# A change to a kernel

A Trainium2 kernel in Tile. Each change is traced through the code before it is run; then its result is given, and at the end why.

## The inputs

From the reference program:

~~~python
D_MODEL = 2048
BATCH = 1
SEQ = 512
DEPTH = 1
N_HEADS = 8
N_KV_HEADS = 2
HEAD_DIM = 128
ATTN_WIDTH = N_HEADS * HEAD_DIM
KV_WIDTH = N_KV_HEADS * HEAD_DIM
Q_BLOCK = 128
ROPE_THETA = 10000.0
ROPE_PAIRS = HEAD_DIM // 4
GRID_W = 64
LRU_WIDTH = D_MODEL // 2
LRU_BLOCKS = 8
LRU_BW = LRU_WIDTH // LRU_BLOCKS
LRU_C = 8.0
CONV_W = 4
CONV_PAD = (2, 1)
MIX_WIDTH = ATTN_WIDTH + LRU_WIDTH
IN_WIDTH = ATTN_WIDTH + 2 * KV_WIDTH + ATTN_WIDTH + 2 * LRU_WIDTH
SPLITS = (ATTN_WIDTH,
          ATTN_WIDTH + KV_WIDTH,
          ATTN_WIDTH + 2 * KV_WIDTH,
          2 * ATTN_WIDTH + 2 * KV_WIDTH,
          2 * ATTN_WIDTH + 2 * KV_WIDTH + LRU_WIDTH)
EPS = 1e-6
kernel_name = "hymba_griffin_axialrope_hybrid_block"
_drawn_inputs = setup_inputs
def setup_inputs(seed: int = 0) -> dict:
    key = jax.random.key(seed)
    ks = jax.random.split(key, 16)
    f32 = jnp.float32
    x = jax.random.normal(ks[0], (BATCH, SEQ, D_MODEL), f32)
    norm_w = 1.0 + 0.02 * jax.random.normal(ks[1], (D_MODEL,), f32)
    w_in = jax.random.normal(ks[2], (D_MODEL, IN_WIDTH), f32) * D_MODEL ** -0.5
    q_norm_w = 1.0 + 0.02 * jax.random.normal(ks[3], (HEAD_DIM,), f32)
    k_norm_w = 1.0 + 0.02 * jax.random.normal(ks[4], (HEAD_DIM,), f32)
    conv_w = jax.random.normal(ks[5], (CONV_W, 1, LRU_WIDTH), f32) * CONV_W ** -0.5
    conv_b = 0.01 * jax.random.normal(ks[6], (LRU_WIDTH,), f32)
    lru_wa = jax.random.normal(ks[7], (2, LRU_BLOCKS, LRU_BW, LRU_BW), f32) * LRU_BW ** -0.5
    lru_ba = 0.01 * jax.random.normal(ks[8], (2, LRU_WIDTH), f32)
    lru_wx = jax.random.normal(ks[9], (2, LRU_BLOCKS, LRU_BW, LRU_BW), f32) * LRU_BW ** -0.5
    lru_bx = 0.01 * jax.random.normal(ks[10], (2, LRU_WIDTH), f32)
    u = jax.random.uniform(ks[11], (2, LRU_WIDTH), f32, minval=0.9, maxval=0.999)
    a0 = u ** (1.0 / LRU_C)
    lru_lambda = jnp.log(a0) - jnp.log1p(-a0)
    attn_norm_w = 1.0 + 0.02 * jax.random.normal(ks[12], (ATTN_WIDTH,), f32)
    lru_norm_w = 1.0 + 0.02 * jax.random.normal(ks[13], (LRU_WIDTH,), f32)
    w_out = jax.random.normal(ks[14], (MIX_WIDTH, D_MODEL), f32) * MIX_WIDTH ** -0.5
    return {"x": x, "norm_w": norm_w, "w_in": w_in, "q_norm_w": q_norm_w, "k_norm_w": k_norm_w,
            "conv_w": conv_w, "conv_b": conv_b, "lru_wa": lru_wa, "lru_ba": lru_ba,
            "lru_wx": lru_wx, "lru_bx": lru_bx, "lru_lambda": lru_lambda,
            "attn_norm_w": attn_norm_w, "lru_norm_w": lru_norm_w, "w_out": w_out}
def setup_inputs(seed=0):
    import zlib
    import numpy as np
    out = dict(_drawn_inputs(seed))
    spreads = {}
    factors = {'norm_w': 3.044,
     'q_norm_w': 7.885,
     'k_norm_w': 7.817,
     'lru_ba': 54.462,
     'lru_bx': 42.226,
     'attn_norm_w': 31.492,
     'lru_norm_w': 29.702,
     'conv_b': 3.218}
    for name, (base, spread) in spreads.items():
        noise = np.random.default_rng([zlib.crc32(name.encode()), seed]).standard_normal(out[name].shape)
        drawn = base * np.exp(spread * noise) if base else spread * noise
        out[name] = __import__('jax').numpy.asarray(drawn.astype(out[name].dtype))
    for name, factor in factors.items():
        out[name] = (out[name] * factor).astype(out[name].dtype)
    return out
~~~

## The kernel

This version passes the check below. Parts that the changes do not touch are left out, as marked.

~~~python
from contextlib import ExitStack
import numpy as np
import concourse.bass as bass
import concourse.tile as tile
from concourse import mybir
from concourse._compat import with_exitstack
from concourse.masks import make_identity
F32 = mybir.dt.float32
F32R = mybir.dt.float32r
AF = mybir.ActivationFunctionType
ALU = mybir.AluOpType
AX = mybir.AxisListType
P = 128
SEQ = 512
DM = 2048
KT = DM // P
NT = SEQ // P
HD = 128
NH = 8
NKV = 2
G = NH // NKV
NB = 8
EPS = 1e-6
GRID_W = 64
ROPE_PAIRS = HD // 4
ROPE_THETA = 10000.0
LRU_K2, LRU_B4 = 12, 9
ATT_K2, ATT_B4 = 9, 9
AHEAD = 600
WARM, WARM2 = 13, 6
STEPS = 2
H = 256
C_Q, C_K, C_GA, C_XR, C_GL = 0, 1024, 1536, 2560, 3584
R_CW, R_CB, R_BA, R_BX, R_LAM, R_AN, R_LN, R_END = 0, 32, 40, 56, 72, 88, 96, 104
@with_exitstack
def hybrid_kernel(
    ctx: ExitStack,
    tc: tile.TileContext,
    x: bass.AP,
    norm_w: bass.AP,
    w_in: bass.AP,
    q_norm_w: bass.AP,
    k_norm_w: bass.AP,
    conv_w: bass.AP,
    conv_b: bass.AP,
    lru_wa: bass.AP,
    lru_ba: bass.AP,
    lru_wx: bass.AP,
    lru_bx: bass.AP,
    lru_lambda: bass.AP,
    attn_norm_w: bass.AP,
    lru_norm_w: bass.AP,
    w_out: bass.AP,
    rope: bass.AP,
    out: bass.AP,
):
    nc = tc.nc
    xf = x.rearrange("b s d -> (b s) d")
    of = out.rearrange("b s d -> (b s) d")
    pools, order = {}, {"left": [], "right": []}
    def opened(name, side):
        pools[name] = tc.alloc_tile_pool(name=name, bufs=1, side=side, reuse_waits="tile")
        order[side].append(name)
        return pools[name]
    def closed(*names):
        for name in names:
            for side in order.values():
                if side and side[-1] == name:
                    side.pop()
                    pools.pop(name).release()
    cp = opened("cp", "left")
    opened("wr", "left")
    opened("xw", "left")
    hring = opened("hq", "right").ring(8 * 2048, name="hring")
    aring = pools["hq"].ring(8 * 2048, name="aring")
    opened("lru", "right")
    ps = ctx.enter_context(tc.tile_pool(name="ps", bufs=4, space=bass.MemoryType.PSUM))
    cnt = [0]
    def nm(s):
        cnt[0] += 1
        return f"{s}_{cnt[0]}"
    def x2():
        return pools["xw"].tile([P, SEQ], F32R, tag="x2", bufs=32, name=nm("x2"))
    def work():
        return ("lru", LRU_K2, LRU_B4) if "lru" in pools else ("att", ATT_K2, ATT_B4)
    def k2(dt=F32, shape=(P, SEQ)):
        pool, n, _ = work()
        return pools[pool].tile(list(shape), dt, tag="k2", bufs=n, name=nm("k2"))
    def b4(dt=F32, shape=(P, 2, SEQ)):
        pool, _, n = work()
        return pools[pool].tile(list(shape), dt, tag="b4", bufs=n, name=nm("b4"))
    def ev():
        for pool, n in (("lru", 4), ("qkv", 8), ("fin", 4)):
            if pool in pools:
                return pools[pool].tile([P, SEQ], F32, tag="ev", bufs=n, name=nm("ev"))
    def pj():
        return ps.tile([P, SEQ], F32, tag="pj", name=nm("pj"))
    def mm():
        return ps.tile([P, SEQ], F32, tag="mm", name=nm("mm"))
    def const(shape, name, dt=F32):
        return cp.tile(list(shape), dt, tag=name, name=name)
    def f(ap):
        return ap.bitcast(F32)
    def mm3(acc, lh, ll, rh, rl, start, stop):
        nc.tensor.matmul(acc, lh, rh, start=start, stop=False)
        nc.tensor.matmul(acc, lh, rl, start=False, stop=False)
        nc.tensor.matmul(acc, ll, rh, start=False, stop=stop)
    ident = const([P, P], "ident")
    make_identity(nc, ident)
    ones = const([P, P], "ones")
    nc.gpsimd.memset(ones, 1.0)
    nhalf = const([P, 48], "nhalf")
    nc.gpsimd.memset(nhalf, -0.5)
    nw_st = const([KT, P], "nw_st")
    vec_st = const([R_END, P], "vec_st")
    def vec_load():
        for lo, src in (
            (R_CW, conv_w.rearrange("t o (n p) -> (t o n) p", p=P)),
            (R_CB, conv_b.rearrange("(n p) -> n p", p=P)),
# ... lines 120 to 124 left out
        ):
            nc.sync.dma_start(vec_st[lo : lo + src.shape[0], :], src)
    nw = const([P, KT], "nw")
    vec = const([P, R_END], "vec")
    def columns(dst, src):
        n = src.shape[0]
        pt = mm()
        nc.tensor.transpose(pt[:, :n], src, ident[:n, :n])
        with tc.high_priority():
            nc.vector.tensor_copy(dst, pt[:, :n])
    def v1(r):
        return vec[:, r : r + 1]
    def wraw(w, r0, c0, nk=1, queue=nc.sync):
        raw = pools["wr"].tile([P, 2, SEQ], F32, tag="wr", bufs=3, name=nm("wr"))
        src = w[r0 : r0 + 2 * P, c0 : c0 + SEQ].rearrange("(k p) e -> p k e", p=P)
        for k in range(nk):
            ks = slice(k * 2 // nk, (k + 1) * 2 // nk)
            queue.dma_start(raw[:, ks, :], src[:, ks, :])
            yield raw
    turn_of = [0]
    def wsplit(raw, k):
        turn_of[0] += k
        pool = pools["wx" if "wx" in pools and turn_of[0] % 2 else "xw"]
        hi = pool.tile([P, SEQ], F32R, tag="wh", bufs=4, name=nm("wh"))
        lo = pool.tile([P, SEQ], F32R, tag="wl", bufs=4, name=nm("wl"))
        nc.scalar.copy(hi, raw[:, k, :])
        nc.vector.tensor_sub(lo, raw[:, k, :], f(hi))
        return hi, lo
    def wload(w, r0, c0):
        with tc.high_priority(AHEAD):
            (raw,) = wraw(w, r0, c0)
            return [wsplit(raw, k) for k in range(2)]
    xh, xl = [None] * KT, [None] * KT
    ssq = const([P, NT, KT // 2], "ssq")
    def xload(c, nk=1):
        xc = b4(shape=(P, NT, 2 * P))
        for k in range(nk):
            ks = slice(k * 2 * P // nk, (k + 1) * 2 * P // nk)
            cs = slice(c * 2 * P + ks.start, c * 2 * P + ks.stop)
            nc.sync.dma_start(xc[:, :, ks], xf[:, cs].rearrange("(t p) d -> p t d", p=P))
            yield xc
    def xturn(xc, kk):
        pt = mm()
        for t in range(NT):
            ks = slice(kk % 2 * P, (kk % 2 + 1) * P)
            nc.tensor.transpose(pt[:, t * P : (t + 1) * P], xc[:, t, ks], ident)
        xh[kk], xl[kk] = x2(), x2()
        nc.scalar.activation(xh[kk], pt, AF.Identity, scale=nw[:, kk : kk + 1])
        nc.vector.scalar_tensor_tensor(
            xl[kk], pt, nw[:, kk : kk + 1], f(xh[kk]), op0=ALU.mult, op1=ALU.subtract
        )
    def xsquare(xc, c):
        for t in range(NT):
            nc.vector.scalar_tensor_tensor(
                xc[:, t, :], xc[:, t, :], 1.0, xc[:, t, :], op0=ALU.mult, op1=ALU.mult,
                accum_out=ssq[:, t, c : c + 1],
            )
    def xchunk(c):
        with tc.high_priority(AHEAD):
            (xc,) = xload(c)
        yield
        with tc.high_priority(AHEAD):
            for k in range(2):
                xturn(xc, 2 * c + k)
        xsquare(xc, c)
        yield
    def rsqrt_mean(dst, src, n, width):
        nc.gpsimd.tensor_scalar(dst, src, 1.0 / n, EPS, op0=ALU.mult, op1=ALU.add)
        nc.gpsimd.tensor_tensor(dst, dst, nhalf[:, :width], op=ALU.pow)
    rstd = const([P, NT], "rstd")
    rbc = const([P, SEQ], "rbc")
    def rows(dst, col, dg):
        for t in range(NT):
            nc.vector.tensor_scalar(dg[:, t, :], ident, col[:, t : t + 1], None, op0=ALU.mult)
        pb = mm()
        nc.tensor.matmul(pb, ones, dg.rearrange("p t q -> p (t q)"), start=True, stop=True)
        nc.vector.tensor_copy(dst, pb)
    def xstats():
        s = const([P, NT], "xsum")
        nc.vector.reduce_sum(s, ssq, axis=AX.X)
        rsqrt_mean(rstd, s, DM, NT)
        rows(rbc, rstd, k2(shape=(P, NT, P)))
    def proj_feat(c0, acc, first=None, given={}):
        acc += [pj() for _ in range(4)]
        for c in range(KT // 2):
            if c == 0 and first:
                for k, (wh, wl) in enumerate(first):
                    for j, (w, x_) in enumerate(((wh, xh), (wl, xh), (wh, xl))):
                        for e in range(4):
                            nc.tensor.matmul(
                                acc[e], w[:, e * P : (e + 1) * P], x_[k],
                                start=k == 0 and j == 0, stop=False,
                            )
                            if (j, e) in ((1, 1), (2, 3)):
                                yield c, 2 * k + j - 1
                        if (k, j) == (0, 0):
                            yield None
                continue
            ws = given[c] if c in given else wload(w_in, c * 2 * P, c0)
            for e in range(4):
                es = slice(e * P, (e + 1) * P)
                for k, (wh, wl) in enumerate(ws):
                    kk = 2 * c + k
                    mm3(acc[e], wh[:, es], wl[:, es], xh[kk], xl[kk], kk == 0, kk == KT - 1)
                yield c, e
    def tok_block(acc, w, r0, c0, lh, ll, nk):
        acc += [pj() for _ in range(NT)]
        for c in range(nk // 2):
            ws = wload(w, r0 + c * 2 * P, c0)
            for t in range(NT):
# ... lines 235 to 238 left out
                yield c, t
    def proj_tok(c0, acc):
        yield from tok_block(acc, w_in, 0, c0, xh, xl, KT)
    def weave(fill, chain):
        for n in chain:
            for _ in range(n):
                next(fill, None)
    def drain(fill):
        for _ in fill:
            pass
    c1 = const([P, 2 * NB], "c1")
    c2 = const([P, 2 * NB], "c2")
    def lru_consts():
        lam = vec[:, R_LAM : R_LAM + 2 * NB]
        w = 2 * NB
        a, y, s, s2, acc = (const([P, w], f"lc{j}") for j in range(5))
        nc.vector.tensor_scalar(a, lam, -1.0, None, op0=ALU.mult)
        nc.vector.tensor_tensor(a, a, lam, op=ALU.max)
        nc.scalar.activation(y, a, AF.Exp, scale=-1.0)
        nc.vector.tensor_scalar(s, y, 2.0, None, op0=ALU.add)
        nc.vector.reciprocal(s, s)
        nc.vector.tensor_mul(s, s, y)
        nc.vector.tensor_mul(s2, s, s)
        nc.vector.tensor_scalar(acc, s2, 1.0 / 17, 1.0 / 15, op0=ALU.mult, op1=ALU.add)
        for j in (13, 11, 9, 7, 5, 3, 1):
            nc.vector.tensor_mul(acc, acc, s2)
            nc.vector.tensor_scalar(acc, acc, 1.0 / j, None, op0=ALU.add)
        nc.vector.tensor_mul(acc, acc, s)
        nc.vector.tensor_scalar(a, lam, -1.0, 0.0, op0=ALU.mult, op1=ALU.max)
        nc.vector.scalar_tensor_tensor(a, acc, 2.0, a, op0=ALU.mult, op1=ALU.add)
        nc.vector.tensor_scalar(c1, a, -8.0, None, op0=ALU.mult)
        nc.vector.tensor_scalar(c2, a, -4.0, None, op0=ALU.mult)
    hp, ap_ = [None] * (NB // 2), [None] * (NH // 2)
    sums = {}
    def evac_bc(acc):
        res = []
        with tc.high_priority():
            for a in acc:
                e = ev()
                nc.vector.tensor_mul(e, a, rbc)
                res.append(e)
        return res
    def lru_half(half, acc):
        grs = []
        for n in range(4 * half, 4 * half + 4):
            gr = k2(shape=(P, 4, P))
            with tc.high_priority(AHEAD):
                nc.sync.dma_start(gr[:, 0:2, :], lru_wa[:, n].rearrange("d c e -> c d e"))
                nc.sync.dma_start(gr[:, 2:4, :], lru_wx[:, n].rearrange("d c e -> c d e"))
            grs.append(gr)
        xrs = evac_bc(acc)
        for b in range(0, 4, 2):
            bs = slice(b, b + 2)
            steps = ((6, 4, 8, 4), (10, 5, 8, 5))[half][bs]
            yield from lru_pair(4 * half + b, xrs[bs], grs[bs], steps, 99 if half and b else 0)
    def lru_pair(n0, xrs, grs, steps, rest):
        xcs, cs, rs, is_, ths = [], [], [], [], []
# ... lines 296 to 344 left out
        for b, n in enumerate((n0, n0 + 1)):
# ... lines 346 to 353 left out
            if b == 0:
                hp[n // 2] = hring.tile([P, 2, SEQ], F32, name=nm("hs"))
            nc.vector.tensor_add(hp[n // 2][:, b, :], i[:, 0, :], i[:, 1, :])
    def lru_squares():
        hsum = pools["rot"].tile([P, 2, SEQ], F32, tag="hsum", name="hsum")
        nc.scalar.activation(hsum, hp[0], AF.Square)
        for pair in hp[1:]:
            yield 2
            sq = pools["rot"].tile([P, 2, SEQ], F32, tag="hsq", bufs=1, name=nm("hsq"))
            nc.scalar.activation(sq, pair, AF.Square)
            nc.vector.tensor_add(hsum, hsum, sq)
        sums["l"] = [hsum[:, k, :] for k in range(2)]
    def rope_consts():
        rq, rk = (pools["rope"].tile([P, NT, 2, HD], F32, name=n, tag=n) for n in ("rq", "rk"))
        for dst, src, sc in ((rk, k_norm_w, 1.0), (rq, q_norm_w, HD**-0.5)):
            nc.sync.dma_start(dst, rope.rearrange("(t p) c d -> p t c d", p=P))
            wb = k2(shape=(P, 2, HD))
            nc.sync.dma_start(wb[:, 0, :], src[None, :].broadcast_to([P, HD]))
            if sc != 1.0:
                nc.vector.tensor_scalar(wb[:, 0, :], wb[:, 0, :], sc, None, op0=ALU.mult)
            nc.vector.tensor_copy(
                wb[:, 1, :].rearrange("p (a s d) -> p a s d", s=2, d=32),
                wb[:, 0, :].rearrange("p (a s d) -> p a s d", s=2, d=32)[:, :, ::-1, :],
            )
            for t in range(NT):
                nc.vector.tensor_mul(dst[:, t], dst[:, t], wb)
        return rq, rk
    def evac_tok(acc, tile_of):
        res = []
        with tc.high_priority():
            for t in range(NT):
                e = tile_of()
                nc.scalar.activation(e, acc[t], AF.Identity, scale=rstd[:, t : t + 1])
                res.append(e)
        return res
    def norm_rope(es, nh, tab):
        es = [e[:, : nh * HD].rearrange("p (h d) -> p h d", d=HD) for e in es]
        rs = []
        for e in es:
            r = pools["rot"].tile([P, nh], F32, tag=f"rr{nh}", bufs=NT, name=nm("rr"))
            for h in range(nh):
                sq = pools["rot"].tile([P, HD], F32, tag="sh", bufs=1, name=nm("sh"))
                nc.scalar.activation(sq, e[:, h, :], AF.Square, accum_out=r[:, h : h + 1])
            rsqrt_mean(r, r, HD, nh)
            rs.append(r)
        for t, (e, r) in enumerate(zip(es, rs)):
            sq = pools["rot"].tile([P, nh, HD], F32, tag="sq", bufs=2, name=nm("sq"))
            nc.vector.tensor_mul(e, e, r[:, :, None].broadcast_to([P, nh, HD]))
            for s in range(2):
                nc.vector.tensor_mul(
                    sq.rearrange("p h (a s d) -> p h a s d", s=2, d=32)[:, :, :, s, :],
                    e.rearrange("p h (a s d) -> p h a s d", s=2, d=32)[:, :, :, 1 - s, :],
                    tab[:, t, 1, :].rearrange("p (a s d) -> p a s d", s=2, d=32)[:, None, :, s, :]
                    .broadcast_to([P, nh, 2, 32]),
                )
            nc.vector.tensor_mul(e, e, tab[:, t, 0, :][:, None, :].broadcast_to([P, nh, HD]))
            nc.vector.tensor_add(e, e, sq)
        return es
# ... lines 412 to 414 left out
    def turn(rot, h):
        pt = mm()
        for t in range(NT):
            nc.tensor.transpose(pt[:, t * P : (t + 1) * P], rot[t][:, h, :], ident)
        return pt
    def split_ps(pt, hi, lo):
        nc.scalar.copy(hi, pt)
        nc.vector.tensor_sub(lo, pt, f(hi))
    def kv(es):
# ... lines 424 to 426 left out
        for t in range(NT):
            vv = es[t][:, NKV * HD :]
            vt = pools["qkv"].tile([P, 2, NKV * HD], F32R, tag="v", bufs=NT, name=nm("v"))
# ... lines 430 to 433 left out
        for h in range(NKV):
            yield (16, 4)[h]
            kt = pools["qkv"].tile([P, 2, SEQ], F32R, tag="kt", bufs=NKV, name=nm("kt"))
# ... lines 437 to 440 left out
        rows(gbc, r, pools["rope"].tile([P, NT, P], F32, tag="kv", bufs=NT, name=nm("kv")))
    def turned(rot, h):
        q = b4(F32R)
        split_ps(turn(rot, h), q[:, 0, :], q[:, 1, :])
        return q[:, 0, :], q[:, 1, :]
    def weights(q, g, t):
# ... lines 447 to 450 left out
        mx = pools["att"].tile([P, 1], F32, tag="mx", bufs=6, name=nm("mx"))
        nc.vector.tensor_reduce(mx, sc, axis=AX.X, op=ALU.max, negate=True)
        p = k2()
        sm = pools["att"].tile([P, 1], F32, tag="sm", bufs=6, name=nm("sm"))
# ... lines 455 to 458 left out
    def turn_weights(p, t, pth, ptl):
        tt = slice(t % 2 * P, (t % 2 + 1) * P)
        pt = mm()
        for s in range(NT):
            nc.tensor.transpose(pt[:, s * P : (s + 1) * P], p[:, s * P : (s + 1) * P], ident)
        p3 = pt.rearrange("p (s q) -> p s q", q=P)
        nc.scalar.copy(pth[:, :, tt], p3)
        nc.vector.tensor_sub(ptl[:, :, tt], p3, f(pth[:, :, tt]))
    def values(h, half, pth, ptl):
# ... lines 468 to 471 left out
        if half == 0 and h % 2 == 0:
            ap_[h // 2] = aring.tile([P, 2, SEQ], F32, name=nm("av"))
        av, asum = ap_[h // 2][:, h % 2, :], sums["a"]
        to = slice(half * 2 * P, (half + 1) * 2 * P)
        nc.vector.tensor_copy(av[:, to], o)
        if half == 1:
            if h == 0:
                nc.scalar.activation(asum, av, AF.Square)
            else:
                sq = k2()
                nc.scalar.activation(sq, av, AF.Square)
                nc.gpsimd.tensor_add(asum, asum, sq)
    def attention(rots):
        qs, ps_, pts = {h: turned(rots[0], h) for h in range(2)}, {}, {}
        yield 13
        last = NH * NT
        for i in range(last + 3):
            h, t = divmod(i, NT)
            if i < last:
                ps_[i] = weights(qs[h], h // G, t)
                if t == 0 and h + 2 < NH:
                    qs[h + 2] = turned(rots[(h + 2) // G], (h + 2) % G)
            j = i - 2
            if 0 <= j < last:
                h, t = divmod(j, NT)
                if t % 2 == 0:
                    pts[j // 2] = b4(F32R, (P, NT, 2 * P)), b4(F32R, (P, NT, 2 * P))
                turn_weights(ps_.pop(j), t, *pts[j // 2])
            j = i - 3
            if j >= 0 and j % 2 == 1:
                values(j // NT, j // 2 % 2, *pts.pop(j // 2))
            yield STEPS
    def gate(gs, pairs, row, sig):
        for e, g in enumerate(gs):
            if e == 0 or sig is not k2:
                ss = [sig() for _ in gs] if sig is k2 else [sig()]
                for s, src in zip(ss, gs if sig is k2 else [g]):
                    nc.scalar.activation(s, src, AF.Sigmoid)
            s = ss[e] if sig is k2 else ss[0]
            yield 4
            dst = pairs[e // 2][:, e % 2, :]
            nc.vector.scalar_tensor_tensor(g, g, v1(row + e), s, op0=ALU.mult, op1=ALU.mult)
            nc.vector.tensor_mul(dst, dst, g)
    def fin_s(shape=(P, SEQ)):
        return pools["fin"].tile(list(shape), F32, tag="s", bufs=2, name=nm("s"))
    def group_rstd(src, name, n):
        pr = mm()
        for t in range(NT):
            for k, part in enumerate(src):
                nc.tensor.matmul(
                    pr[:, t : t + 1], part[:, t * P : (t + 1) * P], ones[:, 0:1],
                    start=k == 0, stop=k == len(src) - 1,
                )
        r = const([P, NT], name)
        nc.vector.tensor_copy(r, pr[:, :NT])
        rsqrt_mean(r, r, n, NT)
        return r
    gbc = const([P, SEQ], "gbc")
    def normed(pair):
        nc.vector.tensor_mul(pair, pair, gbc[:, None, :].broadcast_to([P, 2, SEQ]))
    P1, Q6, Q5, Q7, P2, Q3, Q4 = (0, 0), (5, 5), (4, 3), (3, 4), (2, 2), (6, 1), (1, 6)
    def halves(t):
        return t.rearrange("p k (j e) -> p (k j) e", e=H)
    def combine(src, op):
        res = pools["fin"].tile([P, 4, H], F32, tag="t4", bufs=2, name=nm("t4"))
        a = nc.vector.tensor_tensor
        if op == ALU.add:
            a(res[:, 0:2], src[:, 1:3], src[:, 0:1].broadcast_to([P, 2, H]), op=op)
            a(res[:, 2], res[:, 0], src[:, 2], op=op)
            a(res[:, 3], res[:, 2], src[:, 3], op=op)
        else:
            a(res[:, 0:2], src[:, 0:1].broadcast_to([P, 2, H]), src[:, 1:3], op=op)
            a(res[:, 2], src[:, 1], res[:, 1], op=op)
            a(res[:, 3], src[:, 3], res[:, 2], op=op)
        return res
    def seven(src, op, hi, lo):
        src = halves(src)
        res = combine(src, op)
        for to, part in ((slice(0, 3), src[:, 1:4]), (slice(3, 7), res)):
            nc.scalar.copy(hi[:, to], part)
            nc.vector.tensor_sub(lo[:, to], part, f(hi[:, to]))
    def four(src, hi, lo):
        src = halves(src)
        nc.scalar.copy(hi, src)
        nc.vector.tensor_sub(lo, src, f(hi))
    def kept(pool, n=7):
        return [pool.tile([P, n, H], F32R, tag=t, bufs=1, name=t) for t in (nm("mh"), nm("ml"))]
    def wkept(n):
        i = turn_of[0] % 3
        turn_of[0] += 1
        pool = pools["out" if i else "fin"]
        return [
            pool.tile([P, 7, H], F32R, tag=f"{t}{i}", bufs=1, name=nm(t))[:, :n]
            for t in ("wh", "wl")
        ]
    def outputs(work):
        for c in range(DM // SEQ):
            xt, comb = (
                pools["out"].tile([P, NT, SEQ], F32, tag=t, bufs=1, name=nm(t)) for t in ("xt", "cb")
            )
            cs = slice(c * SEQ, (c + 1) * SEQ)
            rows_ = [slice(t * P, (t + 1) * P) for t in range(NT)]
            for t in range(NT):
                nc.sync.dma_start(xt[:, t], xf[rows_[t], cs])
            acc = {k: pj().rearrange("p (s e) -> p s e", e=H) for k in (P1, Q6, Q5, Q7)}
            own = [mm() for _ in range(NT)]
            fresh = set(acc) | set(range(NT))
            def mult(k, s, ah, al, a, bh, bl, b_, last):
                ts_ = slice(s * P, (s + 1) * P)
                if k in acc:
                    dst, bank = acc[k][:, s, :], k
                else:
                    bank = s if k == Q4 else 2 + s
                    dst = own[bank][:, H:] if k in (P2, Q4) else own[bank][:, :H]
                for lh, rh in ((ah, bh), (ah, bl), (al, bh)):
                    nc.tensor.matmul(
                        dst, lh[:, a, ts_], rh[:, b_, :], start=bank in fresh,
                        stop=last and s == 1 and rh is bh and lh is al, skip_group_check=True,
                    )
                    fresh.discard(bank)
            end = c == DM // SEQ - 1
            lasts = [pj()[:, :H], own[1][:, H:]] if end else []
            def whole(t, ah, al, bh, bl, last):
                ts_ = slice(t % 2 * P, (t % 2 + 1) * P)
                for half in range(2 if t == 1 and end else 1):
                    for k in range(2):
                        a, w = 2 * k + t // 2, slice(2 * k, 2 * k + 2)
                        dst = own[t].rearrange("p (j e) -> p j e", e=H)
                        if t == 1 and end:
                            dst, w = lasts[half], 2 * k + half
                        for j, (lh, rh) in enumerate(((ah, bh), (ah, bl), (al, bh))):
                            new = t == 1 and end and half == 0 and k == 0 and j == 0 and not last
                            nc.tensor.matmul(
                                dst, lh[:, a, ts_], rh[:, w], start=new,
                                stop=last and k == 1 and j == 2, skip_group_check=True,
                            )
            for i, (r0, A) in enumerate(mixed):
                with tc.high_priority(AHEAD):
                    (raw,) = wraw(w_out, r0, c * SEQ)
                    if i < 6:
                        bh, bl = wkept(7)
                        seven(raw, ALU.add, bh, bl)
                    else:
                        bh, bl = wkept(4)
                        four(raw, bh, bl)
                if c == 0:
                    next(work, None)
                    A = mixed[i][1]
                ah, al = A
                if i < 6:
                    for k in (P1, Q6, Q5, Q7, P2, Q3, Q4):
                        for s in range(2):
                            mult(k, s, ah, al, k[0], bh, bl, k[1], i == 5 and k in (P1, Q6, Q5, Q7))
                else:
                    for t in (2, 3, 0, 1):
                        whole(t, ah, al, bh, bl, i == 7)
                if i == 5:
                    with tc.high_priority(AHEAD):
                        def blk(i, j):
                            return comb[:, 2 * i : 2 * i + 2, j * H : (j + 1) * H]
                        v2 = fin_s((P, 2, H))
                        nc.scalar.copy(blk(1, 1), acc[P1])
                        nc.vector.tensor_sub(v2, acc[Q6], blk(1, 1))
                        nc.vector.tensor_add(blk(1, 0), acc[Q5], v2)
                        nc.vector.tensor_add(blk(0, 0), acc[Q7], blk(1, 0))
                        nc.vector.scalar_tensor_tensor(
                            blk(0, 1), acc[Q7], -1.0, v2, op0=ALU.mult, op1=ALU.subtract
                        )
                        nc.vector.tensor_add(xt, xt, comb)
            with tc.high_priority(AHEAD):
                parts = [(t, 0, SEQ, own[t]) for t in (2, 3, 0, 1)]
                if end:
                    parts[3:] = [(1, j * H, (j + 1) * H, lasts[j]) for j in range(2)]
                for t, e0, e1, src in parts:
                    nc.vector.tensor_add(xt[:, t, e0:e1], src, xt[:, t, e0:e1])
                    nc.sync.dma_start(
                        of[rows_[t], cs.start + e0 : cs.start + e1], xt[:, t, e0:e1]
                    )
    ctx.enter_context(tc.manual_schedule(engines={mybir.EngineType.PE}))
    a1, a2, a3, a4, a5 = [], [], [], [], []
    warm, wv = mm(), ones.bitcast(mybir.dt.bfloat16)
    def busy(n):
        for _ in range(n):
            nc.tensor.matmul(warm[:, : 2 * P], wv[:, :P], wv, start=True, stop=True)
    opened("rope", "left")
    busy(WARM)
    s1 = ExitStack()
    s1.enter_context(tc.manual_schedule(engines={mybir.EngineType.SP}))
    s2 = ExitStack()
    s2.enter_context(
        tc.manual_schedule(engines={mybir.EngineType.Activation, mybir.EngineType.DVE})
    )
    given = {}
    with tc.high_priority():
        xs, ws = xload(0, 2), wraw(w_in, 0, C_XR, 2, nc.scalar)
        xc, raw = next(xs), next(ws)
        nc.scalar.dma_start(nw_st, norm_w.rearrange("(k p) -> k p", p=P))
        next(xs), next(ws)
        table = const([P, 1], "table")
        nc.scalar.activation(table, ones[:, :1], AF.Exp)
        columns(nw, nw_st)
        first = [wsplit(raw, 0)]
        xturn(xc, 0)
        busy(WARM2)
    chunks = [xchunk(c) for c in range(1, KT // 2)]
    loads, turns = iter(chunks), iter(chunks)
    for step in proj_feat(C_XR, a1, first, given):
        if step is None:
            with tc.high_priority():
                first.append(wsplit(raw, 1))
                xturn(xc, 1)
            xsquare(xc, 0)
            next(next(loads), None)
            given[1] = wload(w_in, 2 * P, C_XR)
            continue
        c, e = step
        if (e == 0 or e == 2) and c:
            next(next(loads, iter(())), None)
        if (e, c) == (2, 0) or (e == 1 and c) or (e, c) in ((3, 1), (3, 2)):
            next(next(turns, iter(())), None)
        if (c, e) == (1, 2):
            given[2] = wload(w_in, 4 * P, C_XR)
# ... lines 694 to 697 left out
            columns(vec, vec_st)
        if (c, e) == (KT // 2 - 1, 0):
            with tc.high_priority():
                xstats()
    s1.close()
    lru_consts()
    fill = proj_feat(C_XR + SEQ, a2)
    weave(fill, lru_half(0, a1))
    drain(fill)
    rq, rk = rope_consts()
    kvs = []
    def kv_proj():
        yield from proj_tok(C_K, a3)
        kvs.extend(
            evac_tok(
                a3, lambda: pools["rope"].tile([P, SEQ], F32, tag="kv", bufs=NT, name=nm("kv"))
            )
        )
    weave(kv_proj(), lru_half(1, a2))
    closed("lru")
    opened("rot", "left")
    opened("qkv", "right")
    rots = []
    def q_proj(c0, acc):
        yield from proj_tok(c0, acc)
        rots.append(norm_rope(evac_tok(acc, ev), G, rq))
    def both():
        yield from q_proj(C_Q, a4)
        yield from q_proj(C_Q + SEQ, a5)
    fill = both()
    weave(fill, kv(kvs))
    drain(fill)
    closed("rot", "rope", "wx")
    sums["a"] = pools["qkv"].tile([P, SEQ], F32, tag="asum", name="asum")
    opened("att", "right")
    late = []
    def gates():
        todo = iter(())
        for n, (c0, row) in enumerate(((C_GL, R_LN), (C_GL + SEQ, R_LN + 4), (C_GA, R_AN))):
            acc, wait = [], 0
            for k, _ in enumerate(proj_feat(c0, acc)):
                if n == 0 and k >= 16 and k % 4 == 0:
                    normed(hp[k // 4 - 4])
                if wait == 0:
                    wait = next(todo, 99)
                wait -= 1
                yield
            if n < 2:
                todo = gate(evac_bc(acc), hp[2 * n : 2 * n + 2], row, k2)
            else:
                late.extend(evac_bc(acc))
    fill = gates()
    weave(fill, attention(rots))
    for _ in range(6):
        next(fill)
    r = group_rstd([sums["a"]], "r_a", NH * HD)
    closed("att", "qkv")
    opened("fin", "right")
    for _ in range(3):
        next(fill)
    rows(gbc, r, fin_s((P, NT, P)))
    mixed = [[(NH + 2 * q) * P, None] for q in range(4)] + [[2 * q * P, None] for q in range(4)]
    def build(i, pair, where, n=7):
        mixed[i][1] = hi, lo = where(n)
        if n == 7:
            seven(pair, ALU.subtract, hi, lo)
        else:
            four(pair, hi, lo)
    for q in range(4):
        for _ in range(2):
            next(fill, None)
        build(q, hp[q], lambda n: kept(pools["fin"]))
    drain(fill)
    def later():
        for pair in ap_[:2]:
            normed(pair)
        yield 6
        todo = gate(late, ap_[:2], R_AN, fin_s)
        for _ in range(3):
            yield next(todo)
        build(4, ap_[0], lambda n: [hring.tile([P, n, H], F32R, name=nm(t)) for t in ("mh", "ml")])
        yield from todo
        for pair in ap_[2:]:
            normed(pair)
    acc = []
    fill = proj_feat(C_GA + SEQ, acc)
    weave(fill, later())
    drain(fill)
    gs = evac_bc(acc)
    closed("xw")
    opened("out", "left")
    def last_gates():
        yield
        build(5, ap_[1], lambda n: kept(pools["out"]))
        yield
        todo = gate(gs, ap_[2:], R_AN + 4, fin_s)
        for _ in range(3):
            next(todo)
        yield
        build(6, ap_[2], lambda n: kept(pools["out"], n), 4)
        drain(todo)
        yield
        build(7, ap_[3], lambda n: kept(pools["out"], n), 4)
        yield
    outputs(last_gates())
    closed("out", "wr", "cp")
    closed("fin", "hq")
def _rope_table():
    s = np.arange(SEQ)
    row = (s // GRID_W).astype(np.float32)
    col = (s % GRID_W).astype(np.float32)
    ex = -np.arange(ROPE_PAIRS, dtype=np.float32) / np.float32(ROPE_PAIRS)
    inv = np.power(np.float32(ROPE_THETA), ex).astype(np.float32)
    ar, ac = row[:, None] * inv[None, :], col[:, None] * inv[None, :]
    cos = [np.cos(ar), np.cos(ar), np.cos(ac), np.cos(ac)]
    sin = [-np.sin(ar), np.sin(ar), -np.sin(ac), np.sin(ac)]
    return np.stack([np.concatenate(cos, 1), np.concatenate(sin, 1)], 1).astype(np.float32)
_INS = [
    "x", "norm_w", "w_in", "q_norm_w", "k_norm_w", "conv_w", "conv_b", "lru_wa", "lru_ba",
    "lru_wx", "lru_bx", "lru_lambda", "attn_norm_w", "lru_norm_w", "w_out",
]
def kernel(**inputs):
    import concourse.bacc as _bacc
    from concourse.bass_utils import run_bass_kernel_spmd as _run
    nc = _bacc.Bacc("TRN2", target_bir_lowering=False, num_devices=1, dynamic_dma_scratch_size=1024)
    arrays, args = {}, []
    given = [(name, np.ascontiguousarray(inputs[name])) for name in _INS]
    for name, a in given + [("rope", _rope_table())]:
        arrays[f"in_{name}_dram"] = a
        args.append(
            nc.dram_tensor(
                f"in_{name}_dram", a.shape, mybir.dt.from_np(a.dtype), kind="ExternalInput"
            ).ap()
        )
    args.append(nc.dram_tensor("out_0_dram", (1, SEQ, DM), F32, kind="ExternalOutput").ap())
    with tile.TileContext(nc) as tc:
        hybrid_kernel(tc, *args)
    r = _run(nc, [arrays], core_ids=[0])
    return r.results[0]["out_0_dram"]
~~~

## The check

Each version is built for the chip and then run in the instruction-level simulator with its race detector on. The run must end, and the outputs must be finite and agree with the reference within bounds. A version can fail by a data race, a semaphore race, a deadlock, NaN or inf, wrong values, a read of memory that it has not written, or a refusal by the build. The simulator fills memory that was never written with NaN and refuses most reads of bytes that still belong to an earlier tile. Tile gives a tile its slot at its first write; tiles of one tag take their slots in the order in which the code first writes them, while other ready work may be reordered; a deadlock over slots is found when the kernel is built.

## Change 1, to the kernel above

~~~diff
--- before.py
+++ after.py
@@ -75,6 +75,7 @@
     aring = pools["hq"].ring(8 * 2048, name="aring")
     opened("lru", "right")
     ps = ctx.enter_context(tc.tile_pool(name="ps", bufs=4, space=bass.MemoryType.PSUM))
+    dp = ctx.enter_context(tc.tile_pool(name="dp", bufs=1, space=bass.MemoryType.DRAM))
     cnt = [0]
     def nm(s):
         cnt[0] += 1
@@ -550,103 +551,211 @@
         for to, part in ((slice(0, 3), src[:, 1:4]), (slice(3, 7), res)):
             nc.scalar.copy(hi[:, to], part)
             nc.vector.tensor_sub(lo[:, to], part, f(hi[:, to]))
-    def four(src, hi, lo):
-        src = halves(src)
+    def kept(pool, n=7):
+        return [pool.tile([P, n, H], F32R, tag=t, bufs=1, name=t) for t in (nm("mh"), nm("ml"))]
+    mixed = [[(NH + 2 * q) * P, None] for q in range(4)] + [[2 * q * P, None] for q in range(4)]
+    NW, WF = 9, 3
+    wn = [0]
+    def operand(src):
+        i = wn[0] % NW
+        wn[0] += 1
+        pool = pools["fin" if i < WF else "out"]
+        hi, lo = (
+            pool.tile([P, SEQ], F32R, tag=f"{t}{i}", bufs=1, name=nm(t)) for t in ("oh", "ol")
+        )
         nc.scalar.copy(hi, src)
         nc.vector.tensor_sub(lo, src, f(hi))
-    def kept(pool, n=7):
-        return [pool.tile([P, n, H], F32R, tag=t, bufs=1, name=t) for t in (nm("mh"), nm("ml"))]
-    def wkept(n):
-        i = turn_of[0] % 3
-        turn_of[0] += 1
-        pool = pools["out" if i else "fin"]
-        return [
-            pool.tile([P, 7, H], F32R, tag=f"{t}{i}", bufs=1, name=nm(t))[:, :n]
-            for t in ("wh", "wl")
-        ]
+        return hi, lo
+    def raw2():
+        return pools["wr"].tile([P, 2, SEQ], F32, tag="wr", bufs=3, name=nm("wr"))
+    def blk(i, k, j, n=1):
+        r0 = mixed[i][0] + k * P
+        return w_out[r0 : r0 + P, j * SEQ : (j + n) * SEQ]
+    TA, TB, TC, TD = range(4)
+    tsum = [
+        [dp.tile([P, 2, SEQ], F32, tag=f"ts{c}{k}", bufs=1, name=nm("ts")) for k in range(4)]
+        for c in range(4)
+    ]
+    def sums_in_dram():
+        def two(c, k, j):
+            r0 = mixed[2 * c][0]
+            w = w_out[r0 : r0 + 4 * P, j * SEQ : (j + 1) * SEQ]
+            return w.rearrange("(n k p) e -> p k n e", k=2, p=P)[:, k]
+        def put(c, t, src):
+            nc.gpsimd.dma_start(tsum[c][t], src)
+        def add(c, t, src):
+            nc.gpsimd.dma_start(tsum[c][t], src, accum_op=ALU.add)
+        for c0 in (0, 2):
+            cs = (c0, c0 + 1)
+            for c in cs:
+                yield put(c, TA, two(c, 0, 1))
+                yield put(c, TB, two(c, 1, 0))
+            for c in cs:
+                yield add(c, TA, two(c, 0, 0))
+                yield add(c, TB, two(c, 0, 0))
+            for c in cs:
+                yield put(c, TC, tsum[c][TA])
+            for c in cs:
+                yield add(c, TC, two(c, 1, 0))
+            for c in cs:
+                yield put(c, TD, tsum[c][TC])
+            for c in cs:
+                yield add(c, TD, two(c, 1, 1))
+    def out_loads(g, second, i):
+        n, c = (i % 2, i // 2)
+        if g == 0:
+            t = [tsum[c][k][:, n, :] for k in range(4)]
+            if not second:
+                for srcs in ((blk(i, 0, 1), t[TC]), (t[TA], t[TB])):
+                    raw = raw2()
+                    for k, src in enumerate(srcs):
+                        nc.sync.dma_start(raw[:, k], src)
+                    yield raw[:, 0]
+                    yield raw[:, 1]
+            else:
+                raw = raw2()
+                nc.sync.dma_start(raw.rearrange("p k e -> p (k e)"), blk(i, 1, 0, 2))
+                yield raw[:, 1]
+                yield raw[:, 0]
+                raw = raw2()
+                nc.sync.dma_start(raw[:, 0], t[TD])
+                yield raw[:, 0]
+        elif not second:
+            r1, r2 = raw2(), raw2()
+            r0 = mixed[i][0]
+            nc.sync.dma_start(
+                r1, w_out[r0 : r0 + 2 * P, 2 * SEQ : 3 * SEQ].rearrange("(k p) e -> p k e", p=P)
+            )
+            nc.sync.dma_start(r2[:, 0], blk(i, 0, 3))
+            yield r2[:, 0]
+            kept_c[i] = aring.tile([P, SEQ], F32, name=nm("tc"))
+            nc.vector.tensor_add(r2[:, 1], r2[:, 0], r1[:, 0])
+            nc.vector.tensor_add(kept_c[i], r2[:, 1], r1[:, 1])
+            yield kept_c[i]
+            yield r2[:, 1]
+            nc.vector.tensor_add(r1[:, 0], r1[:, 0], r1[:, 1])
+            yield r1[:, 0]
+        else:
+            raw = raw2()
+            nc.sync.dma_start(raw.rearrange("p k e -> p (k e)"), blk(i, 1, 2, 2))
+            yield raw[:, 1]
+            yield raw[:, 0]
+            nc.vector.tensor_add(kept_c[i], kept_c[i], raw[:, 1])
+            yield kept_c[i]
+    kept_c = {}
+    PASS = (((0, "P1"), (5, "Q6"), (4, "Q5"), (3, "Q7")), ((2, "P2"), (6, "Q3"), (1, "Q4")))
+    TAIL = 2
+    def uses():
+        for g in range(2):
+            for second in range(2):
+                ops = len(PASS[second])
+                for i in range(8 - TAIL):
+                    for k in range(ops):
+                        yield g, second, k, i
+                for k in range(ops):
+                    for i in range(8 - TAIL, 8):
+                        yield g, second, k, i
+    order_ = list(uses())
+    ready, src_of, todo_ = {}, {}, [0]
+    def prepare(upto):
+        while todo_[0] < min(upto, len(order_)):
+            g, second, k, i = use = order_[todo_[0]]
+            todo_[0] += 1
+            if (g, second, i) not in src_of:
+                src_of[g, second, i] = out_loads(g, second, i)
+            ready[use] = operand(next(src_of[g, second, i]))
+    def residual(g):
+        xt = []
+        for t in range(NT):
+            xt.append(pools["out"].tile([P, 2 * SEQ], F32, tag="xt", bufs=NT, name=nm("xt")))
+            nc.sync.dma_start(xt[t], xf[t * P : (t + 1) * P, 2 * g * SEQ : 2 * (g + 1) * SEQ])
+        return xt
+    def store(g, t, j, part=slice(0, SEQ), queue=None):
+        cs = slice(j * SEQ + part.start, j * SEQ + part.stop)
+        os_ = slice(2 * g * SEQ + cs.start, 2 * g * SEQ + cs.stop)
+        (queue or nc.gpsimd).dma_start(of[t * P : (t + 1) * P, os_], xts[g][t][:, cs])
+    xts = {}
     def outputs(work):
-        for c in range(DM // SEQ):
-            xt, comb = (
-                pools["out"].tile([P, NT, SEQ], F32, tag=t, bufs=1, name=nm(t)) for t in ("xt", "cb")
-            )
-            cs = slice(c * SEQ, (c + 1) * SEQ)
-            rows_ = [slice(t * P, (t + 1) * P) for t in range(NT)]
-            for t in range(NT):
-                nc.sync.dma_start(xt[:, t], xf[rows_[t], cs])
-            acc = {k: pj().rearrange("p (s e) -> p s e", e=H) for k in (P1, Q6, Q5, Q7)}
-            own = [mm() for _ in range(NT)]
-            fresh = set(acc) | set(range(NT))
-            def mult(k, s, ah, al, a, bh, bl, b_, last):
-                ts_ = slice(s * P, (s + 1) * P)
-                if k in acc:
-                    dst, bank = acc[k][:, s, :], k
-                else:
-                    bank = s if k == Q4 else 2 + s
-                    dst = own[bank][:, H:] if k in (P2, Q4) else own[bank][:, :H]
-                for lh, rh in ((ah, bh), (ah, bl), (al, bh)):
+        bank, tmp, at = {}, {}, [0]
+        def take(key):
+            bank[key] = pj() if at[0] % 8 >= 4 else mm()
+            at[0] += 1
+            return bank[key]
+        def tm(tag, s):
+            tmp[tag, s] = fin_ev()
+            return tmp[tag, s]
+        def fin_ev():
+            return pools["fin"].tile([P, SEQ], F32, tag="ev", bufs=4, name=nm("ev"))
+        def done(g, name, s):
+            xt = xts[g]
+            b00, b01 = xt[s][:, :SEQ], xt[s][:, SEQ:]
+            b10, b11 = xt[2 + s][:, :SEQ], xt[2 + s][:, SEQ:]
+            v = nc.vector
+            if name == "P1":
+                nc.scalar.copy(tm("a", s), bank[name, s])
+            elif name == "Q6":
+                v.tensor_sub(tm("b", s), bank[name, s], tmp["a", s])
+                v.tensor_add(b11, b11, tmp["a", s])
+            elif name == "Q5":
+                v.tensor_add(tm("c", s), bank[name, s], tmp["b", s])
+                v.tensor_add(b10, b10, tmp["c", s])
+            elif name == "Q7":
+                v.tensor_add(tmp["c", s], bank[name, s], tmp["c", s])
+                v.tensor_add(tmp["b", s], bank[name, s], tmp["b", s])
+                v.tensor_add(b00, b00, tmp["c", s])
+                v.tensor_sub(b01, b01, tmp["b", s])
+                store(g, s, 0)
+            elif name == "P2":
+                v.tensor_add(b11, bank[name, s], b11)
+                store(g, 2 + s, 1)
+            elif name == "Q3":
+                v.tensor_add(b10, bank[name, s], b10)
+                store(g, 2 + s, 0, queue=nc.sync if g else None)
+            elif g == 0 or s == 0:
+                v.tensor_add(b01, bank[name, s], b01)
+                store(g, s, 1, queue=nc.sync if g else None)
+            else:
+                for h in range(2):
+                    hs = slice(h * H, (h + 1) * H)
+                    v.tensor_add(b01[:, hs], bank[name, s][h][:, :H], b01[:, hs])
+                    store(g, s, 1, hs, nc.sync)
+        def mult(use, s):
+            g, second, k, i = use
+            a, name = PASS[second][k]
+            ah, al = mixed[i][1]
+            bh, bl = ready[use]
+            ts_ = slice(s * P, (s + 1) * P)
+            last = g == 1 and name == "Q4" and s == 1
+            if i == 0:
+                bank[name, s] = [take((name, 2)), take((name, 3))] if last else take((name, s))
+            for h in range(2 if last else 1):
+                dst = bank[name, s][h][:, :H] if last else bank[name, s]
+                es = slice(h * H, (h + 1) * H) if last else slice(0, SEQ)
+                for j, (lh, rh) in enumerate(((ah, bh), (ah, bl), (al, bh))):
                     nc.tensor.matmul(
-                        dst, lh[:, a, ts_], rh[:, b_, :], start=bank in fresh,
-                        stop=last and s == 1 and rh is bh and lh is al, skip_group_check=True,
+                        dst, lh[:, a, ts_], rh[:, es], start=i == 0 and j == 0,
+                        stop=i == 7 and j == 2,
                     )
-                    fresh.discard(bank)
-            end = c == DM // SEQ - 1
-            lasts = [pj()[:, :H], own[1][:, H:]] if end else []
-            def whole(t, ah, al, bh, bl, last):
-                ts_ = slice(t % 2 * P, (t % 2 + 1) * P)
-                for half in range(2 if t == 1 and end else 1):
-                    for k in range(2):
-                        a, w = 2 * k + t // 2, slice(2 * k, 2 * k + 2)
-                        dst = own[t].rearrange("p (j e) -> p j e", e=H)
-                        if t == 1 and end:
-                            dst, w = lasts[half], 2 * k + half
-                        for j, (lh, rh) in enumerate(((ah, bh), (ah, bl), (al, bh))):
-                            new = t == 1 and end and half == 0 and k == 0 and j == 0 and not last
-                            nc.tensor.matmul(
-                                dst, lh[:, a, ts_], rh[:, w], start=new,
-                                stop=last and k == 1 and j == 2, skip_group_check=True,
-                            )
-            for i, (r0, A) in enumerate(mixed):
-                with tc.high_priority(AHEAD):
-                    (raw,) = wraw(w_out, r0, c * SEQ)
-                    if i < 6:
-                        bh, bl = wkept(7)
-                        seven(raw, ALU.add, bh, bl)
-                    else:
-                        bh, bl = wkept(4)
-                        four(raw, bh, bl)
-                if c == 0:
-                    next(work, None)
-                    A = mixed[i][1]
-                ah, al = A
-                if i < 6:
-                    for k in (P1, Q6, Q5, Q7, P2, Q3, Q4):
-                        for s in range(2):
-                            mult(k, s, ah, al, k[0], bh, bl, k[1], i == 5 and k in (P1, Q6, Q5, Q7))
-                else:
-                    for t in (2, 3, 0, 1):
-                        whole(t, ah, al, bh, bl, i == 7)
-                if i == 5:
-                    with tc.high_priority(AHEAD):
-                        def blk(i, j):
-                            return comb[:, 2 * i : 2 * i + 2, j * H : (j + 1) * H]
-                        v2 = fin_s((P, 2, H))
-                        nc.scalar.copy(blk(1, 1), acc[P1])
-                        nc.vector.tensor_sub(v2, acc[Q6], blk(1, 1))
-                        nc.vector.tensor_add(blk(1, 0), acc[Q5], v2)
-                        nc.vector.tensor_add(blk(0, 0), acc[Q7], blk(1, 0))
-                        nc.vector.scalar_tensor_tensor(
-                            blk(0, 1), acc[Q7], -1.0, v2, op0=ALU.mult, op1=ALU.subtract
-                        )
-                        nc.vector.tensor_add(xt, xt, comb)
-            with tc.high_priority(AHEAD):
-                parts = [(t, 0, SEQ, own[t]) for t in (2, 3, 0, 1)]
-                if end:
-                    parts[3:] = [(1, j * H, (j + 1) * H, lasts[j]) for j in range(2)]
-                for t, e0, e1, src in parts:
-                    nc.vector.tensor_add(xt[:, t, e0:e1], src, xt[:, t, e0:e1])
-                    nc.sync.dma_start(
-                        of[rows_[t], cs.start + e0 : cs.start + e1], xt[:, t, e0:e1]
-                    )
+            if i == 7:
+                done(g, name, s)
+        for n, use in enumerate(order_):
+            g, second, k, i = use
+            prepare(n + NW - 1)
+            if n == 0:
+                xts[0] = residual(0)
+            if use == (0, 1, 2, 7):
+                pass
+            if use == (1, 0, 0, 0):
+                xts[1] = residual(1)
+            if g == 0 and not second and k == 0:
+                next(work, None)
+            if i < 8 - TAIL:
+                for s in range(2):
+                    mult(use, s)
+            elif i == 7:
+                for s in range(2):
+                    for m in range(8 - TAIL, 8):
+                        mult((g, second, k, m), s)
     ctx.enter_context(tc.manual_schedule(engines={mybir.EngineType.PE}))
     a1, a2, a3, a4, a5 = [], [], [], [], []
     warm, wv = mm(), ones.bitcast(mybir.dt.bfloat16)
@@ -701,13 +810,19 @@
                 xstats()
     s1.close()
     lru_consts()
+    jobs = sums_in_dram()
     fill = proj_feat(C_XR + SEQ, a2)
     weave(fill, lru_half(0, a1))
     drain(fill)
     rq, rk = rope_consts()
     kvs = []
+    def paced(steps, n):
+        for k, step in enumerate(steps):
+            if k % n == n // 2:
+                next(jobs, None)
+            yield step
     def kv_proj():
-        yield from proj_tok(C_K, a3)
+        yield from paced(proj_tok(C_K, a3), 8)
         kvs.extend(
             evac_tok(
                 a3, lambda: pools["rope"].tile([P, SEQ], F32, tag="kv", bufs=NT, name=nm("kv"))
@@ -719,7 +834,7 @@
     opened("qkv", "right")
     rots = []
     def q_proj(c0, acc):
-        yield from proj_tok(c0, acc)
+        yield from paced(proj_tok(c0, acc), 8)
         rots.append(norm_rope(evac_tok(acc, ev), G, rq))
     def both():
         yield from q_proj(C_Q, a4)
@@ -736,6 +851,8 @@
         for n, (c0, row) in enumerate(((C_GL, R_LN), (C_GL + SEQ, R_LN + 4), (C_GA, R_AN))):
             acc, wait = [], 0
             for k, _ in enumerate(proj_feat(c0, acc)):
+                if k % 6 == 2:
+                    next(jobs, None)
                 if n == 0 and k >= 16 and k % 4 == 0:
                     normed(hp[k // 4 - 4])
                 if wait == 0:
@@ -756,13 +873,9 @@
     for _ in range(3):
         next(fill)
     rows(gbc, r, fin_s((P, NT, P)))
-    mixed = [[(NH + 2 * q) * P, None] for q in range(4)] + [[2 * q * P, None] for q in range(4)]
-    def build(i, pair, where, n=7):
-        mixed[i][1] = hi, lo = where(n)
-        if n == 7:
-            seven(pair, ALU.subtract, hi, lo)
-        else:
-            four(pair, hi, lo)
+    def build(i, pair, where):
+        mixed[i][1] = hi, lo = where(7)
+        seven(pair, ALU.subtract, hi, lo)
     for q in range(4):
         for _ in range(2):
             next(fill, None)
@@ -779,11 +892,14 @@
         yield from todo
         for pair in ap_[2:]:
             normed(pair)
+    drain(jobs)
     acc = []
     fill = proj_feat(C_GA + SEQ, acc)
     weave(fill, later())
     drain(fill)
     gs = evac_bc(acc)
+    with tc.high_priority(AHEAD):
+        prepare(WF)
     closed("xw")
     opened("out", "left")
     def last_gates():
@@ -794,12 +910,15 @@
         for _ in range(3):
             next(todo)
         yield
-        build(6, ap_[2], lambda n: kept(pools["out"], n), 4)
+        build(6, ap_[2], lambda n: kept(pools["out"]))
         drain(todo)
         yield
-        build(7, ap_[3], lambda n: kept(pools["out"], n), 4)
+        build(7, ap_[3], lambda n: kept(pools["out"]))
         yield
-    outputs(last_gates())
+    with tc.manual_schedule(
+        engines={mybir.EngineType.Activation, mybir.EngineType.DVE, mybir.EngineType.SP}
+    ):
+        outputs(last_gates())
     closed("out", "wr", "cp")
     closed("fin", "hq")
 def _rope_table():
~~~

### Trace

1. Hunks in order.
 - `dp`: a DRAM pool.
 - Output stage: `four` and `wkept` go. New are `operand` (tags `oh{i}`/`ol{i}`, 9 slots, 0 to 2 in `fin`, 3 to 8 in `out`), `raw2` (tag `wr`, `bufs=3`), the DRAM tiles `tsum`, `sums_in_dram`, `out_loads`, `kept_c` in `aring`, `uses`, `prepare`, `residual` (tag `xt`, 4 slots), `store`, and a new `outputs` with `take` over tags `mm`/`pj`.
 - `jobs` is created after `lru_consts()` and stepped through `paced` and in `gates`.
 - `mixed` moves up; `build` always makes seven blocks.
 - `drain(jobs)` comes before the last gate projection; `prepare(WF)` before `closed("xw")`.
 - `outputs` runs with Activation, DVE and SP in manual order, and PE was manual already.

2. Algebra. With b0, b1 (upper k block) and b2, b3 (lower), the old `seven(..., ALU.add, ...)` gives 0..6 = b1, b2, b3, b0+b1, b0+b2, b0+b1+b2, and that plus b3. `PASS` keeps the left index a; the right ones run P1: b1, Q6: TC, Q5: TA, Q7: TB, then P2: b3, Q3: b2, Q4: TD. For g=0, `((blk(i, 0, 1), t[TC]), (t[TA], t[TB]))` yields b1, TC, TA, TB; the second pass yields `raw[:, 1]` = b3, `raw[:, 0]` = b2, then TD. For g=1: b1, `kept_c[i]` = TC, `r2[:, 1]` = TA, then b0+b2. All agree with the pass order.

3. DRAM sums. Does `two` pick the right rows? For c=0, r0 is 8·128 and four row blocks are viewed as n, k, p, so `[:, k]` has shape [p, 2, e], n choosing i=2c or 2c+1; `out_loads` uses `n, c = (i % 2, i // 2)`. TA is put with b1 then accumulates b0; TB is put with b2 then accumulates b0; TC copies TA and adds b2; TD copies TC and adds b3. An accumulating DMA must not overlap another access to its bytes, and the Trainium skill requires accumulation to be issued from GpSimd; `nc.gpsimd.dma_start(..., accum_op=ALU.add)` is, and these are pool tiles whose dependencies Tile tracks. `drain(jobs)` precedes every `prepare`, so all writes precede the reads in code.

4. PSUM. `take` uses `mm` for at%8 = 0..3 and `pj` for 4..7. The first pass takes 8 tiles, 4 of each tag. The second takes P2 and Q3 (mm), Q4 (pj). For g=1, P1 takes at=14, 15 (pj), Q6 and Q5 mm, Q7 pj; P2 pj; Q3 and Q4 s=0 mm, and the last pair takes at=27 (mm), 28 (pj). Each reuse follows in code the `done` that read the old bank, and each group opens with `start=i == 0 and j == 0` in a bank of its own. No bank shares two groups.

5. Operand slots. At step n, `prepare(n + NW - 1)` makes uses up to n+7. Use n+7 reuses the slot of use n-2. In the tail, i=6 is multiplied at the i=7 step. For k>0, if n is an i=7 step, n-2 is the previous op's i=7, multiplied already; if n is an i=6 step, n-2 is the previous op's i=6, multiplied at n-1; for k=0, n-2 is an i=5 use, multiplied at its own step. The nine slots suffice.

6. `work`. `next(work, None)` runs at g=0, first pass, k=0 for each i. Its second call builds 5, its fourth 6, its fifth 7. `mult` reads `mixed[5]` at i=5 and `mixed[6]` in the tail, both later. `mixed[4]` came from `later()`.

7. Space in bytes. `wr` 3·4096 = 12288. `hq` 32768. `fin`: `ev` 8192, `s` 4096, `t4` 8192, four kept pairs 57344, `oh`/`ol` 12288: 90112. `out`: three kept pairs 43008, six operand pairs 24576, `xt` 16384: 83968. `cp` about 7.5 KB from the printed constants. Total about 226,650, against 224 KiB = 229,376 less a scratch argument of 1024, if that is per-partition bytes: under 2 KB to spare, with some lines left out. It fits on the printed terms. `aring` holds eight `kept_c` of 2048 = 16384, exactly its size, after the `ap_` pairs were last read by the builds.

8. Slots of `wr`, g=0. For i<6 the ops of one i run together: raw A is finished before raw B, so at most two or three are live. In the tail, order is k outer, i inner: k=0 opens A(6), A(7); k=1 finishes them; k=2 opens B(6), B(7). At k=2, B(6) takes the third slot and B(7) needs A(6), whose last reader, the `operand` of (k=1, i=6), stands earlier in code. This is satisfied. The second pass holds one tile per i, similarly satisfied.

9. Slots of `wr`, g=1 first pass. Each generator starts with `r1, r2 = raw2(), raw2()`, loads both, and yields `r2[:, 0]`. For i=0..5 the four ops run in succession, so two tiles are live and the following i needs one freed one; earlier readers free it. For the tail, `for k in range(ops): for i in range(8 - TAIL, 8)` gives (k=0, i=6), (k=0, i=7), (k=1, i=6), and so on. How many tiles are live after (0, 7)? r1(6), r2(6), r1(7), r2(7): four under a tag of `bufs=3`.

10. Are r1(6) or r2(6) releasable before r2(7) is written? r1(6) is still read by `nc.vector.tensor_add(r2[:, 1], r2[:, 0], r1[:, 0])` and the next add at (k=1, i=6), and rewritten and read at (k=3, i=6). r2(6) is read at k=1 and its `r2[:, 1]` by `operand` at k=2. r1(7) is in use by its own later adds. So all three slots are occupied by tiles with accesses later in code, and the write `nc.sync.dma_start(r2[:, 0], blk(i, 0, 3))` for i=7 has no slot until one of them ends.

11. Could those later accesses run first? `operand(r2(7)[:, 0])` emits `nc.scalar.copy(hi, src)` and `nc.vector.tensor_sub(lo, src, f(hi))` before the i=6 adds in code. `outputs` is inside `manual_schedule` with DVE and Activation, so DVE must issue that `tensor_sub` before the `tensor_add` pair of (1, 6). The `tensor_sub` needs r2(7), r2(7) needs a slot, and the slot needs the `tensor_add` behind it on DVE. The cycle closes whichever of the three tiles is taken. The lookahead in `prepare` does not alter this order: `todo_` walks `order_` one at a time.

12. Could anything widen the tag? `raw2` and `wraw` both name `bufs=3`, and the diff leaves `wraw` alone. `src_of` creates one generator per (g, second, i), so i=6 and i=7 are separate and both suspended with their tiles live.

13. Remaining places: `store` from GpSimd and SP writes slices of `xt`; `residual(1)` waits for the g=0 stores, all earlier in code, so that is ordered. In the last pass, `done` for Q4, s=1, reads the two separate half banks. Neither adds a fault.

14. Weighing. The tight SBUF total is only possible trouble and sums below the limit. The slot cycle in the tail of g=1's first pass is certain: four `wr` tiles are needed at once under three slots, with DVE in manual order behind the starved load. Deadlocks over slots are found at build, ahead of any value being computed. The forecast is a deadlock.

Verdict before the run: it deadlocks (chance of passing: 4 in 100).

### Result

The version deadlocked.

~~~text
DeadlockException: Deadlock detected!
Tile wr_1227_5752 (needed by I-5754, InstDMACopy from kernel.py::629) is waiting for a slot of tag 'wr' of pool 'wr' (bufs=3); all of that tag's slots are held by wr_1222_5737, wr_1223_5738, wr_1226_5751.
If the tiles on a line above must be live at the same time, raise bufs= for their tag or give some of them another tag.
  line 952, in kernel: with tile.TileContext(nc) as tc:
~~~

## Trying a fix

Steps 9 to 11 found this. The holders `wr_1222`, `wr_1223` and `wr_1226` fit r1(6), r2(6) and r1(7), and the starved `wr_1227` fits r2(7), under `bufs=3`. The pair `r1, r2` can become one `wr` tile; a fourth slot of 4096 bytes exceeds step 7's room.

~~~diff
--- before.py
+++ after.py
@@ -622,18 +622,18 @@
                 yield raw[:, 0]
         elif not second:
-            r1, r2 = raw2(), raw2()
+            r1 = raw2()
+            kept_c[i] = aring.tile([P, SEQ], F32, name=nm("tc"))
             r0 = mixed[i][0]
             nc.sync.dma_start(
                 r1, w_out[r0 : r0 + 2 * P, 2 * SEQ : 3 * SEQ].rearrange("(k p) e -> p k e", p=P)
             )
-            nc.sync.dma_start(r2[:, 0], blk(i, 0, 3))
-            yield r2[:, 0]
-            kept_c[i] = aring.tile([P, SEQ], F32, name=nm("tc"))
-            nc.vector.tensor_add(r2[:, 1], r2[:, 0], r1[:, 0])
-            nc.vector.tensor_add(kept_c[i], r2[:, 1], r1[:, 1])
+            nc.sync.dma_start(kept_c[i], blk(i, 0, 3))
             yield kept_c[i]
-            yield r2[:, 1]
-            nc.vector.tensor_add(r1[:, 0], r1[:, 0], r1[:, 1])
+            nc.vector.tensor_add(r1[:, 1], r1[:, 0], r1[:, 1])
+            nc.vector.tensor_add(r1[:, 0], r1[:, 0], kept_c[i])
+            nc.vector.tensor_add(kept_c[i], kept_c[i], r1[:, 1])
+            yield kept_c[i]
             yield r1[:, 0]
+            yield r1[:, 1]
         else:
             raw = raw2()
~~~

b1 lands in `kept_c[i]`; three in-place adds leave TB and TA in `r1` and TC in `kept_c[i]`, yielded in the old order. The tail then holds two `wr` tiles, and the next pass finds a third slot. `aring` still holds 8 tiles of 2048 bytes, now first written by DMA after the `ap_` reads. TC is summed in another order, a rounding difference only. The tight SBUF total and the untested DRAM accumulates remain the main risks. Chance of passing: 77 in 100.

The patched version passed the check.

The run confirms that one `wr` tile per generator ends the deadlock, and that the outputs stay within the bounds with the sums made in place and TC added in its new order; the patched version was not run on a chip. The patch cures the fault for the check, and the space total and the DRAM accumulates passed with it. It gives up a place for b1 apart from the sums: the sum TC now overwrites b1 and has to wait for the operand's reads of it.

## Why change 1 failed

The rule comes from the message: a new tile of a tag needs a slot, and here each holder's release stood behind the starved load in DVE's fixed order. Before the change, `wraw` made one raw tile per row block, and `seven` or `four` read it in full before the next was made. No raw tile of the output stage stayed alive from one block to the next, so three slots were enough in any block order.

On a chip. The build stops while the instructions are being ordered, so no program exists and nothing reaches a chip.

The trace in hindsight. The forecast was right. Steps 9 to 11 decided it, and they hold: the count of four tiles under three slots and the DMA that step 10 quotes are what the build met. Step 7 had a doubt about space. The patched version keeps the same `wr`, `fin`, `out` and `hq` tags and builds, so the total fits. The sums in DRAM (step 3) and the operand slots (step 5) are unchanged in the patched version, whose outputs agree with the reference; the first run stopped before any value was computed.

To carry over. When several generators keep tiles across yields and a loop alternates between them, count the tiles alive at the point where the most are suspended, including a tail in a different loop order, against the tag's `bufs`.
